# A change to a kernel

A Trainium2 kernel in Tile for eight cores. Each change is traced through the code before it is run; then its result is given, and at the end why.

## The inputs

From the reference program:

~~~python
D_MODEL = 1024
BATCH = 1
SEQ = 1024
DEPTH = 2
D_MIX = D_MODEL
DN_HEADS = 4
DN_HEAD_DIM = 128
DN_WIDTH = DN_HEADS * DN_HEAD_DIM
DN_CONV = 4
CHUNK = 64
SC_WIDTH = D_MIX - DN_WIDTH
SC_GROUPS = 4
SC_GROUP_DIM = SC_WIDTH // SC_GROUPS
SC_CONV = 3
D_FF = ((8 * D_MODEL + 3 * 256 - 1) // (3 * 256)) * 256
W_IN_COLS = 4 * DN_WIDTH + 2 * DN_HEADS + 3 * SC_WIDTH
EPS = 1e-6
kernel_name = 'hybrid_gdn_shortconv_swiglu'
_drawn_inputs = setup_float32
def setup_float32(seed: int = 0) -> dict:
    key = jax.random.key(0)
    ks = jax.random.split(key, 16)
    f32 = jnp.float32
    def nrm(k, shape, scale):
        return jax.random.normal(k, shape, f32) * scale
    def gain(k, shape):
        return 1.0 + 0.02 * jax.random.normal(k, shape, f32)
    x = nrm(ks[0], (BATCH, SEQ, D_MODEL), 1.0)
    norm1_g = gain(ks[1], (DEPTH, D_MODEL))
    w_in = nrm(ks[2], (DEPTH, D_MODEL, W_IN_COLS), D_MODEL ** -0.5)
    dn_conv_w = nrm(ks[3], (DEPTH, DN_CONV, 3 * DN_WIDTH), DN_CONV ** -0.5)
    dn_a_log = jnp.log(jax.random.uniform(ks[4], (DEPTH, DN_HEADS), f32, 1.0, 16.0))
    dt = jnp.exp(jax.random.uniform(ks[5], (DEPTH, DN_HEADS), f32, math.log(1e-3), math.log(1e-1)))
    dn_dt_bias = dt + jnp.log(-jnp.expm1(-dt))
    dn_norm_g = gain(ks[6], (DEPTH, DN_HEAD_DIM))
    sc_conv_w = nrm(ks[7], (DEPTH, SC_CONV, SC_WIDTH), SC_CONV ** -0.5)
    sc_norm_g = gain(ks[8], (DEPTH, SC_WIDTH))
    w_out = nrm(ks[9], (DEPTH, D_MIX, D_MODEL), D_MIX ** -0.5)
    norm2_g = gain(ks[10], (DEPTH, D_MODEL))
    ffn_w_gate = nrm(ks[11], (DEPTH, D_MODEL, D_FF), D_MODEL ** -0.5)
    ffn_w_up = nrm(ks[12], (DEPTH, D_MODEL, D_FF), D_MODEL ** -0.5)
    ffn_w_down = nrm(ks[13], (DEPTH, D_FF, D_MODEL), D_FF ** -0.5)
    final_norm_g = gain(ks[14], (D_MODEL,))
    return {'x': x, 'norm1_g': norm1_g, 'w_in': w_in, 'dn_conv_w': dn_conv_w,
            'dn_a_log': dn_a_log, 'dn_dt_bias': dn_dt_bias, 'dn_norm_g': dn_norm_g,
            'sc_conv_w': sc_conv_w, 'sc_norm_g': sc_norm_g, 'w_out': w_out,
            'norm2_g': norm2_g, 'ffn_w_gate': ffn_w_gate, 'ffn_w_up': ffn_w_up,
            'ffn_w_down': ffn_w_down, 'final_norm_g': final_norm_g}
def setup_float32(seed=0):
    import zlib
    import numpy as np
    out = dict(_drawn_inputs(seed))
    spreads = {}
    factors = {'dn_norm_g': 5.197, 'sc_norm_g': 3.296, 'norm2_g': 3.07, 'final_norm_g': 2.871}
    for name, (base, spread) in spreads.items():
        noise = np.random.default_rng([zlib.crc32(name.encode()), seed]).standard_normal(out[name].shape)
        drawn = base * np.exp(spread * noise) if base else spread * noise
        out[name] = __import__('jax').numpy.asarray(drawn.astype(out[name].dtype))
    for name, factor in factors.items():
        out[name] = (out[name] * factor).astype(out[name].dtype)
    return out
def setup_inputs():
    return {k: jnp.asarray(v).astype(jnp.bfloat16) for k, v in setup_float32(0).items()}
~~~

## The kernel

This version passes the check below. Parts that the changes do not touch are left out, as marked.

~~~python
import contextlib
import math
import concourse.bass as bass
from concourse import mybir
from concourse.libnrt import PhysicalAddress, get_dma_mask_from_physical, logical_to_physical_core_id
G8 = [list(range(8))]
AF = mybir.ActivationFunctionType
ALU = mybir.AluOpType
F32 = mybir.dt.float32
BF = mybir.dt.bfloat16
EPS = 1e-6
ET = mybir.EngineType
def input_shard_spec():
    h4 = ("core_a", "core_b")
    a8 = ("core_a", "core_b", "hbm")
    return {
        "dn_a_log": (None, h4),
        "dn_dt_bias": (None, h4),
        "sc_conv_w": (None, None, h4),
        "sc_norm_g": (None, h4),
        "ffn_w_gate": (None, None, a8),
        "ffn_w_up": (None, None, a8),
        "ffn_w_down": (None, a8, None),
    }
T_K, T_Q, T_V, T_Z, T_GC, T_HV, T_GB = range(7)
FT = [(0, 128), (128, 128), (256, 96)]
def kernel(tc, ins, outs):
# ... lines 28 to 42 left out
    ):
        order.enter_context(tc.manual_schedule(engines={ET.PE, ET.Activation, ET.DVE, ET.Pool, ET.SP}))
        def ps(dtype=F32, cols=512, name="ps"):
            return pp.tile([128, cols], dtype, tag="ps", name=name)
        c_one = cp.tile([128, 1], F32, name="c_one")
        dve.memset(c_one[:], 1.0)
        warm = cp.tile([128, 1], F32, name="warm")
        x_bf = wp.tile([128, 1024], BF, name="x_bf", tag="xbf")
        parn = [cp.tile([128, 128], BF, name=f"parn{i}") for i in range(2)]
        dve.memset(parn[0][:], 0.0)
        dve.memset(parn[1][:], 0.0)
        par = cp.tile([128, 128], BF, name="par")
# ... lines 55 to 61 left out
        hs = cp.tile([128, 4], BF, name="hs")
        def load_params():
            h_pl = nc.gpsimd.partition_id() // 2
            pool.dma_start(out=par[0:24, :], in_=ins["dn_conv_w"][:, :, :].rearrange("l t (j w) -> (l t j) w", j=3)[:, bass.ds(h_pl * 128, 128)])
            pool.dma_start(out=par[24:30, :], in_=ins["sc_conv_w"][:, :, :].rearrange("l t c -> (l t) c"))
            pool.dma_start(out=par[30:32, :], in_=ins["dn_norm_g"][:, :])
            pool.dma_start(out=par[32:34, :], in_=ins["sc_norm_g"][:, :])
        offs = {T_K: 512, T_Q: 0, T_V: 1024, T_Z: 1536, T_GB: 2056, T_GC: 2568, T_HV: 3080}
        wab8 = [cp.tile([128, 8, 8], BF, name=f"wab8_{l}") for l in range(2)]
        def load_wab(l):
            nc.sync.dma_start(out=wab8[l][:], in_=ins["w_in"][l, :, 2048:2056].rearrange("(k p) c -> p k c", p=128))
        load_wab(0)
        def hold(t, src):
            if src is not None:
                nc.sync.dma_start(out=t, in_=src)
        def load_win(l, t, lo, hi):
            for i in range(lo, hi):
                nc.sync.dma_start(
                    out=t[:, :, i, :],
                    in_=ins["w_in"][l, :, bass.ds(h_sp * 128 + offs[i], 128)].rearrange("(k p) c -> p k c", p=128),
                )
        def win_tile(l):
            return cp.tile([128, 8, 7, 128], BF, name=f"win_{l}", tag="win")
        win = win_tile(0)
        load_win(0, win, 0, 3)
        def load_wout(l, after):
            t = cp.tile([128, 8, 1024], BF, name=f"wout_{l}", tag="wout")
            hold(t[0:1, 0, 0:1], after)
            nc.sync.dma_start(out=t[:], in_=ins["w_out"][l].rearrange("(k p) c -> p k c", p=128))
            return t
        def load_wgu(l, after):
            r = []
            for nm in ("gate", "up"):
                t = cp.tile([128, 8, 352], BF, name=f"w{nm}_{l}", tag="w" + nm)
                hold(t[0:1, 0, 0:1], after)
                nc.sync.dma_start(out=t[:], in_=ins["ffn_w_" + nm][l].rearrange("(k p) c -> p k c", p=128))
                r.append(t)
            return r
        def load_wd(l, after):
            t = cp.tile([128, 3, 1024], BF, name=f"wd_{l}", tag="wd")
            for m, (o, n) in enumerate(FT):
                hold(t[0:1, m, 0:1], after)
                nc.sync.dma_start(out=t[0:n, m, :], in_=ins["ffn_w_down"][l, o : o + n, :])
            return t
        def tri(name, op, base, cm, step, fill, on, dtype):
            t = cp.tile([128, 128], dtype, name=name)
            pool.memset(t[:], on)
            pool.affine_select(out=t[:], in_=t[:], pattern=[[step, 128]], compare_op=op, fill=fill,
                               base=base, channel_multiplier=cm)
            return t
        ident = tri("ident", ALU.is_equal, 0, 1, -1, 0.0, 1.0, BF)
        load_params()
        wab0 = [cp.tile([128, 8, 128], BF, name=f"wab_{l}") for l in range(2)]
        ones = cp.tile([128, 128], BF, name="ones")
        dve.memset(ones[:], 1.0)
        zeros = cp.tile([128, 512], BF, name="zeros")
        dve.memset(zeros[:], 0.0)
        onesm = cp.tile([128, 128], BF, name="onesm")
        dve.memset(onesm[:], 1.0 / 128)
        onese = cp.tile([128, 128], BF, name="onese")
        dve.memset(onese[:], EPS * 128)
        onef = cp.tile([128, 128], F32, name="onef")
        dve.memset(onef[:], 1.0)
        mhalf = cp.tile([128, 4], F32, name="mhalf")
        dve.memset(mhalf[:], -0.5)
        c_eps = cp.tile([128, 1], F32, name="c_eps")
        dve.memset(c_eps[:], EPS)
        c_oeps = cp.tile([128, 1], F32, name="c_oeps")
        dve.memset(c_oeps[:], EPS * 128 * EPS)
        par8 = cp.tile([128, 4, 2], F32, name="par8")
        dve.memset(par8[:, :, 0:1], 1.0)
        dve.memset(par8[:, :, 1:2], 0.0)
        first_half = cp.tile([128, 1], F32, name="first_half")
        dve.tensor_copy(first_half[:], par8[:].rearrange("p a b -> p (a b)")[:, bass.ds(pid_v, 1)])
        identF = cp.tile([128, 128], F32, name="identF")
        dve.tensor_copy(identF[:], ident[:])
        def per_g(shape, name):
            return [cp.tile(shape, BF, name=f"{name}{g}") for g in range(2)]
# ... lines 140 to 143 left out
        ysend = [cp.tile([128, 8, 8, 64], BF, name="ysend")] * 2
        yrecv = [cp.tile([128, 8, 8, 64], BF, name="yrecv")] * 2
        s_all = []
        for l in range(2):
            s_all.append(cp.tile([128, 9, 128], BF, name=f"s_all{l}"))
        osend = cp.tile([128, 2, 8, 64], BF, name="osend")
        orecv = cp.tile([128, 2, 8, 64], BF, name="orecv")
        for g in range(2):
            dve.memset(own8[g][:, :, :, 0:3], 0.0)
        def norm_sq(g):
            sq = rp.tile([128, 512], BF, name="sq", tag="sq")
            act.activation(sq[:], x[:, g].rearrange("p k t -> p (k t)"), AF.Square)
            return sq
        def norm_gain(g, col):
            xg = rp.tile([128, 8, 64], F32, name="xg", tag="xg")
            pool.tensor_tensor(xg[:], x[:, g], ncol[:, col : col + 8].unsqueeze(2).to_broadcast([128, 8, 64]), ALU.mult)
            return xg
        def norm_rows(sq):
            p = ps(cols=8, name="msc")
            for k in range(8):
                pe.matmul(p[0:64, 0:1], sq[:, 64 * k : 64 * k + 64], ones[:, 0:1], start=(k == 0), stop=(k == 7))
            m = rp.tile([64, 1], F32, name="ms", tag="ms")
            dve.tensor_scalar(m[:], p[0:64, 0:1], 1.0 / 1024, EPS, ALU.mult, ALU.add)
            return m
        def norm_dg(m):
            r = rp.tile([64, 1], F32, name="rstd", tag="rstd")
            pool.tensor_tensor(r[:], m[:], mhalf[0:64, 0:1], ALU.pow)
            dg = rp.tile([64, 64], F32, name="dg", tag="dg")
            dve.tensor_scalar_mul(dg[:], identF[0:64, 0:64], r[:])
            return dg
        def norm_bc(dg):
            rb = ps(cols=64, name="rb")
            pe.matmul(rb[:], onef[0:64, :], dg[:], start=True, stop=True)
            return lambda s: rb[:, 32 * s : 32 * s + 32]
        def norm_lnexp(sq):
            p = ps(cols=64, name="msb")
            for k in range(8):
                pe.matmul(p[:], ones[:], sq[:, 64 * k : 64 * k + 64], start=(k == 0), stop=(k == 7))
            r = rp.tile([128, 64], F32, name="nrs", tag="nrs")
            act.activation(r[:], p[:], AF.Abs_reciprocal_sqrt, scale=1.0 / 1024, bias=c_eps[:])
            return r[:]
        def bck(rb, lo, hi, n=8):
            return rb[:, lo:hi].unsqueeze(1).to_broadcast([128, n, hi - lo])
        def cpy(p, o, i):
            if p == 0:
                dve.tensor_copy(o, i)
            else:
                act.activation(o, i, AF.Copy)
        def prep_mix(g, xg, rb):
            ov = own8[g][:].rearrange("p (h s) k c -> p s h k c", s=2)
            for s in range(2):
                dve.tensor_tensor(ov[:, s, 0, :, 3:35], xg[:, :, 32 * s : 32 * s + 32], bck(rb(s), 0, 32), ALU.mult)
                if s and g:
                    dve.tensor_copy(ov[:, 1, 0, :, 0:3], ov[:, 0, 0, :, 32:35])
                act.activation(ov[:, s, 1], ov[:, s, 0], AF.Copy)
            for hh in range(2, 4):
                dve.tensor_copy(own8[g][:, 2 * hh : 2 * hh + 2], own8[g][:, 0:2])
        def a2a(cc, sem, dst, src, pat):
            inc = cc.remote_dma_broadcast_einops(dst, src, remote_sem=cc.sems[sem], rearrange=pat)
            cc.wait_inc(cc.sems[sem], inc, acquire=[dst])
        def send_own(cc, sem, g):
            a2a(cc, sem, hT1[g][:], own8[g][:], "R p S k f -> S p R k f")
        for l in range(2):
            dve.memset(wab0[l][:], 0.0)
        x = cp.tile([128, 2, 8, 64], F32, name="x")
        sq_t = wp.tile([128, 1024], BF, name="sq_t", tag="lg")
        ss = wp.tile([128, 1], F32, name="ss")
        act.activation(sq_t[:], x_bf[:], AF.Square, accum_out=ss[:])
        pcol = cp.tile([128, 34], F32, name="pcol")
        ncol = cp.tile([128, 40], F32, name="ncol")
# ... lines 214 to 217 left out
        rs0 = wp.tile([128, 1], F32, name="rs0")
# ... lines 219 to 225 left out
        def xT(i, g):
            return xTs[i][:].rearrange("p (k s g t) -> p k s g t", k=4, s=2, g=2)[:, :, :, g, :]
        def st(ap):
            return ap.rearrange("p k (s t) -> p k s t", s=2)
        def gain0(g):
            for i in range(2):
                dve.tensor_tensor(st(xg0s[g][:, 4 * i : 4 * i + 4]), xT(i, g),
                                  ncol[:, 4 * i : 4 * i + 4].unsqueeze(2).unsqueeze(3).to_broadcast([128, 4, 2, 32]), ALU.mult)
        def keep_warm0(n):
            p = ps(name="warmp")
            for i in range(n):
                pe.matmul(p[:], ones[:], zeros[:], start=True, stop=True)
        xg0s = [rp.tile([128, 8, 64], F32, name="xg", tag="xg") for g in range(2)]
        keep_warm0(2)
        gain0(0)
        dg0 = wp.tile([128, 128], F32, name="dg0")
# ... lines 242 to 262 left out
        def make_wab(l):
            t = wab0[l]
            for j in range(2):
                dve.tensor_copy(t[:, :, j : j + 1], wab8[l][:, :, bass.ds(h_v + 4 * j, 1)])
            wab.append(t)
        for l in range(2):
            diag.append(cp.tile([128, 15, 128], BF, name=f"diag_{l}"))
        def make_diag(l, lo=0, hi=15):
            for j in range(lo, hi):
                col = 12 * l + 3 * (j % 4) + (1, 0, 2)[j // 4] if j < 12 else 24 + 3 * l + j - 12
                dve.tensor_scalar(diag[l][:, j, :], ident[:], pcol[:, col : col + 1], 0.5 if j < 12 else 1.0, ALU.mult, ALU.mult)
        make_wab(0)
        dve.tensor_copy(pcol[:], parT2[:, 0:34])
        parT3 = ps(BF, 128, "parT3")
        pe.transpose(parT3[:], parn[1][:], ident[:])
        dve.tensor_copy(ncol[:, 16:40], parT3[:, 16:40])
        hsf = cp.tile([128, 4], F32, name="hsf")
        dve.tensor_copy(hsf[:], hs[:])
        nega = cp.tile([128, 2], F32, name="nega")
        act.preload_act_table_set("exp_and_others")
        act.activation(nega[:], hsf[:, 0:2], AF.Exp)
        dve.tensor_scalar_mul(nega[:], nega[:], -1.0)
        halfg = cp.tile([128, 2], F32, name="halfg")
        dve.tensor_scalar_mul(halfg[:], pcol[:, 30:32], 0.5)
        make_diag(0, 0, 4)
        Uf = tri("Uf", ALU.is_ge, 0, -1, 1, 0.0, 1.0, F32)
        SLf = tri("SLf", ALU.is_gt, 0, 1, -1, 0.0, 1.0, F32)
        SLb = tri("SLb", ALU.is_gt, 0, 1, -1, 0.0, 1.0, BF)
        for l in range(2):
            pool.memset(s_all[l][:, 0:1, :], 0.0)
        bdm = cp.tile([128, 128], BF, name="bdm")
        obm = cp.tile([128, 128], BF, name="obm")
        def make_masks():
            dve.memset(bdm[:], 0.0)
            for b in range(4):
                sl = slice(32 * b, 32 * b + 32)
                dve.memset(bdm[sl, sl], 1.0)
            dve.tensor_tensor(bdm[:], bdm[:], SLb[:], ALU.mult)
            dve.tensor_tensor(obm[:], SLb[:], bdm[:], ALU.subtract)
        def cs(c):
            return slice(128 * c, 128 * c + 128)
        def bcm(t, n):
            return t[:].unsqueeze(1).to_broadcast([128, n, 128])
        def c4(ap, n=4):
            return ap.rearrange("p (a b) -> p a b", a=n)
        class Mixer:
            def __init__(self, l, W):
                self.l, self.W = l, W
                self.bufs = {i: wp.tile([128, 515], BF, name=f"pb{i}", tag=f"pb{i}") for i in (T_K, T_Q, T_V, T_GC)}
                self.cv = wp.tile([128, 515], BF, name="cv", tag="cv")
                self.gbt = wp.tile([128, 512], BF, name="gbt", tag="gbt")
                self.zs = wp.tile([128, 512], BF, name="zs", tag="zs")
                self.abrow = [wp.tile([128, 256], F32, name=f"abrow{g}", tag=f"dargT_{g}") for g in range(2)]
                self.so = {i: [wp.tile([128, 256], BF, name=f"so{i}_{p}", tag=f"so{i}_{p}") for p in range(2)] for i in (T_K, T_Q, T_V)}
                self.yb = [wp.tile([128, 256], BF, name=f"yb{p}", tag=f"yb{p}") for p in range(2)]
                self.p = {}
            def mm(self, i, g, k0=0, k1=8):
                if k0 == 0:
                    self.p[i] = ps(name=f"proj{i}")
                p = self.p[i]
                for k in range(k0, k1):
                    lhs = wab[self.l][:, k, :] if i == 9 else self.W[:, k, i, :]
                    pe.matmul(p[:, 0:256].rearrange("p (r t) -> p r t", r=8), lhs, hT1[g][:, :, k, 3:35],
                              start=(k == 0), stop=(k == 7))
            def halos(self, tiles):
                self.h = ps(cols=32, name="halo")
                for n, i in enumerate(tiles):
                    for k in range(8):
                        pe.matmul(self.h[:, 4 * n : 4 * n + 3], self.W[:, k, i, :], hT1[1][:, 7, k, 0:3], start=(k == 0), stop=(k == 7))
                bufs = self.bufs
                for n, i in enumerate(tiles):
                    if i in bufs:
                        dve.tensor_copy(bufs[i][:, 0:3], self.h[:, 4 * n : 4 * n + 3])
                    else:
                        dve.tensor_tensor(self.cv[:, 0:3], self.h[:, 4 * n : 4 * n + 3], bufs[T_GC][:, 0:3], ALU.mult)
            def evac(self, i, g):
                bufs, p = self.bufs, self.p[i]
                sl = slice(256 * g, 256 * g + 256)
                bl = slice(3 + 256 * g, 259 + 256 * g)
                if i in (T_K, T_V):
                    dve.tensor_copy(bufs[i][:, bl], p[:, 0:256])
                elif i in (T_Q, T_GC):
                    act.activation(bufs[i][:, bl], p[:, 0:256], AF.Copy)
                elif i == T_HV:
                    dve.tensor_tensor(self.cv[:, bl], p[:, 0:256], bufs[T_GC][:, bl], ALU.mult)
                elif i == T_GB:
                    act.activation(self.gbt[:, sl], p[:, 0:256], AF.Copy)
                elif i == T_Z:
                    zt = rp.tile([128, 256], F32, name="zt", tag="zt")
                    act.activation(zt[:], p[:, 0:256], AF.Tanh, scale=0.5)
                    self.zfin = lambda: dve.scalar_tensor_tensor(self.zs[:, sl], zt[:], 1.0, p[:, 0:256], ALU.add, ALU.mult)
                    if g == 0:
                        self.zfin()
                elif i == 9:
                    cpy(g, self.abrow[g][:], p[:, 0:256])
            def proj(self, i, g):
                self.mm(i, g)
                self.evac(i, g)
            def conv(self, buf, off, taps, d0, p, lo, hi):
                c = ps(cols=256, name="conv")
                for j in range(taps):
                    b = off + j + 256 * p
                    pe.matmul(c[:, lo:hi], diag[self.l][:, d0 + j, :], buf[:, b + lo : b + hi], start=(j == 0), stop=(j == taps - 1))
                return c
            def silu(self, i, p, lo=0, hi=256):
                self.silu_b(i, p, self.silu_a(i, p, lo, hi), lo, hi)
            def silu_a(self, i, p, lo=0, hi=256):
                return self.conv(self.bufs[i], 0, 4, {T_K: 0, T_Q: 4, T_V: 8}[i], p, lo, hi)
            def silu_b(self, i, p, c, lo=0, hi=256):
                th = rp.tile([128, 256], F32, name="th", tag="th")
                act.activation(th[:, lo:hi], c[:, lo:hi], AF.Tanh)
                dve.scalar_tensor_tensor(self.so[i][p][:, lo:hi], th[:, lo:hi], 1.0, c[:, lo:hi], ALU.add, ALU.mult)
            def silu3(self, i):
                d0 = {T_K: 0, T_Q: 4, T_V: 8}[i]
                c = self.conv(self.bufs[i], 0, 4, d0, 0, 0, 3)
                m = rp.tile([128, 3], F32, name="m3", tag="m3")
                dve.tensor_scalar_max(m[:], c[:, 0:3], -40.0)
                act.activation(m[:], m[:], AF.Exp, scale=-2.0)
                act.activation(m[:], m[:], AF.Ln, bias=c_one[:])
                act.activation(m[:], m[:], AF.Exp, scale=-1.0)
                dve.scalar_tensor_tensor(self.so[i][0][:, 0:3], c[:, 0:3], 2.0, m[:], ALU.mult, ALU.mult)
            def short(self, p, lo=0, hi=256):
                c = self.conv(self.cv, 1, 3, 12, p, lo, hi)
                dve.tensor_tensor(self.yb[p][:, lo:hi], c[:, lo:hi], self.gbt[:, 256 * p + lo : 256 * p + hi], ALU.mult)
        def keep_warm(n):
            if n == 0:
                return
            p = ps(name="warmp")
            for i in range(n):
                pe.matmul(p[:], ident[:], diag[0][:, 0:4, :].rearrange("p a b -> p (a b)"), start=True, stop=True)
        order.close()
        order.enter_context(tc.manual_schedule(engines={ET.PE, ET.Activation, ET.DVE, ET.SP}))
        class Scal:
            def __init__(self, l, p):
                self.l, self.p = l, p
                def t(nm, n=2):
                    return wp.tile([128, n], F32, name=f"{nm}_{p}", tag=f"{nm}_{p}")
                self.av, self.aab, self.ae, self.g = t("av"), t("aab"), t("ae"), t("g")
                self.bcl, self.beta, self.rk2, self.rk, self.sV, self.sK, self.sA = (
                    t("bcl"), t("beta"), t("rk2"), t("rk"), t("sV"), t("sK"), t("sA"))
                self.cum, self.ecol, self.ssk = t("cum"), t("ecol", 6), t("ssk")
                def m(nm, dt=BF):
                    return wp.tile([128, 256], dt, name=f"{nm}_{p}", tag=f"{nm}_{p}")
                self.Dec, self.DecT, self.ecum = m("Dec"), m("DecT"), m("ecum")
                self.darg, self.dargT, self.cumr = m("darg", F32), m("dargT", F32), m("cumr", F32)
            def cols(self, abrow):
                self.abp = ps(cols=4, name="abp")
                for c in range(2):
                    pe.matmul(self.abp[:, 2 * c : 2 * c + 2], abrow[:, cs(c)], identF[:, 0:2], start=True, stop=True)
            def logs(self):
                a2 = self.abp[:].rearrange("p (a b) -> p a b", b=2)
                l = self.l
                dve.tensor_scalar_add(self.av[:], a2[:, :, 1], hsf[:, 2 + l : 3 + l])
                dve.scalar_tensor_tensor(self.aab[:], self.av[:], -1.0, self.av[:], ALU.mult, ALU.min)
                dve.tensor_scalar_max(self.bcl[:], a2[:, :, 0], -80.0)
                act.activation(self.ae[:], self.aab[:], AF.Exp)
                act.activation(self.ae[:], self.ae[:], AF.Ln, bias=c_one[:])
                act.activation(self.bcl[:], self.bcl[:], AF.Exp, scale=-1.0)
            def logs2(self):
                l = self.l
                dve.scalar_tensor_tensor(self.g[:], self.av[:], 0.0, self.ae[:], ALU.max, ALU.add)
                dve.tensor_scalar_mul(self.g[:], self.g[:], nega[:, l : l + 1])
                dve.tensor_scalar_add(self.bcl[:], self.bcl[:], 1.0)
                dve.reciprocal(self.beta[:], self.bcl[:])
            def cums(self):
                self.cps = ps(cols=8, name="cps")
                g = self.g
                pe.matmul(self.cps[:, 0:2], Uf[:], g[:], start=True, stop=True)
                pe.matmul(self.cps[:, 2:4], onef[:], g[:], start=True, stop=True)
                pe.matmul(self.cps[:, 4:6], SLf[:], g[:], start=True, stop=True)
                self.cump = ps(cols=256, name="cump")
                for c in range(2):
                    pe.matmul(self.cump[:, cs(c)], g[:, c : c + 1].to_broadcast([128, 128]), Uf[:], start=True, stop=True)
                dve.tensor_copy(self.cum[:], self.cps[:, 0:2])
                for c in range(2):
                    dve.tensor_scalar(self.darg[:, cs(c)], self.cump[:, cs(c)], self.cum[:, c : c + 1], 0.0, ALU.subtract, ALU.max)
            def decays(self):
                act.activation(self.ecol[:], self.cps[:, 0:6], AF.Exp)
                act.activation(self.Dec[:], self.darg[:], AF.Exp, scale=-1.0)
                act.activation(self.cumr[:], self.cump[:], AF.Copy)
            def decays2(self):
                for c in range(2):
                    pool.tensor_scalar(self.dargT[:, cs(c)], self.cumr[:, cs(c)], self.cum[:, c : c + 1], 0.0, ALU.subtract, ALU.min)
            def decays3(self):
                act.activation(self.ecum[:], self.cumr[:], AF.Exp)
                act.activation(self.DecT[:], self.dargT[:], AF.Exp)
                pool.affine_select(out=c4(self.DecT[:], 2), in_=c4(self.DecT[:], 2), pattern=[[0, 2], [1, 128]], compare_op=ALU.is_ge,
                                   fill=0.0, base=0, channel_multiplier=-1)
            def knorm(self, cks):
                dve.tensor_scalar_add(self.ssk[:], cks, EPS)
                dve.reciprocal(self.rk2[:], self.ssk[:])
                dve.scalar_tensor_tensor(self.sA[:], self.beta[:], -1.0, self.rk2[:], ALU.mult, ALU.mult)
                pool.tensor_tensor(self.rk[:], self.ssk[:], mhalf[:, 0:2], ALU.pow)
            def knorm2(self):
                dve.tensor_tensor(self.sK[:], self.sA[:], self.ecol[:, 0:2], ALU.mult)
                dve.tensor_tensor(self.sV[:], self.beta[:], self.rk[:], ALU.mult)
        def pr(p):
            return slice(256 * p, 256 * p + 256)
        def g0_steps(l, m):
            sc = Scal(l, 0)
            def s0():
                m.proj(9, 0)
            def s1():
                m.proj(T_K, 0)
            def s2():
                m.mm(T_Q, 0)
            def s3():
                m.mm(T_V, 0)
            def s4():
                m.evac(T_Q, 0)
                m.evac(T_V, 0)
                m.silu(T_K, 0, 3, 256)
                sc.cols(m.abrow[0])
                m.proj(T_Z, 0)
                m.silu(T_Q, 0, 3, 256)
                m.silu(T_V, 0, 3, 256)
                act.preload_act_table_set("natural_log_exp_and_others")
                sc.logs()
                sc.logs2()
                m.proj(T_GC, 0)
                m.proj(T_HV, 0)
            return sc, [s0, s1] if l == 0 else [s0, s1, s2, s3, s4]
        mx = Mixer(0, win)
        sc0, steps = g0_steps(0, mx)
        for f in steps:
            f()
        for l in range(2):
            proj, mm, evac = mx.proj, mx.mm, mx.evac
            sc1 = Scal(l, 1)
            scs = [sc0, sc1]
            kT, qT, vT = mx.so[T_K], mx.so[T_Q], mx.so[T_V]
            def two(name, shape=(128, 256), tag=None):
                return [wp.tile(list(shape), BF, name=f"{name}{p}", tag=f"{tag or name}{p}") for p in range(2)]
            At, ksq, Adt, Aot, Ad, ktok, Kd = two("At"), two("ksq"), two("Adt"), two("Aot"), two("Ad"), two("ktok"), two("Kd")
            Rr = two("Rr", (128, 2, 256))
            qsq, qdec, qkT = two("qsq"), two("qdec"), two("qkT")
            Gp, Xs, Xps, Ps, Pts = ([None, None] for _ in range(5))
            MMs, Mts, M2s, Rs, R1p = ([None, None] for _ in range(5))
            def tok(col):
                return col.unsqueeze(2).to_broadcast([128, 2, 128])
            def gram(p):
                act.activation(ksq[p][:], kT[p][:], AF.Square)
                Gp[p] = ps(cols=264, name="Gp")
                for c in range(2):
                    pe.matmul(Gp[p][:, cs(c)], kT[p][:, cs(c)], kT[p][:, cs(c)], start=(c == 0), stop=(c == 1))
                for c in range(2):
                    pe.matmul(Gp[p][:, 256 + c : 257 + c], ksq[p][:, cs(c)], ones[:, 0:1], start=(c == 0), stop=(c == 1))
            def adt(p):
                for c in range(2):
                    dve.scalar_tensor_tensor(At[p][:, cs(c)], Gp[p][:, cs(c)], scs[p].sA[:, c : c + 1], scs[p].Dec[:, cs(c)], ALU.mult, ALU.mult)
                dve.tensor_tensor(c4(Adt[p][:], 2), c4(At[p][:], 2), bcm(bdm, 2), ALU.mult)
                pool.tensor_tensor(c4(Aot[p][:], 2), c4(At[p][:], 2), bcm(obm, 2), ALU.mult)
            def solve_start(p):
                Ap = ps(BF, 256, "Ap")
                for c in range(2):
                    pe.transpose(Ap[:, cs(c)], Adt[p][:, cs(c)], ident[:])
                act.activation(Ad[p][:], Ap[:], AF.Copy)
                X = rp.tile([128, 256], BF, name="X", tag=f"X{p}")
                dve.tensor_tensor(c4(X[:], 2), c4(Ap[:], 2), bcm(ident, 2), ALU.add)
                Xs[p] = X
                Ps[p], Pts[p] = Ad[p][:], Adt[p][:]
            def solve_x0(p):
                Xps[p] = ps(cols=256, name="Xp")
                pe.matmul(Xps[p][:], ident[:], Xs[p][:], start=True, stop=True)
            nxtP = [None, None]
            def level(p, lev):
                Ptp = ps(cols=512 if p == 0 else 256, name="Ptp")
                last = lev == 3
                for c in range(2):
                    pe.matmul(Ptp[:, cs(c)], Ps[p][:, cs(c)], Pts[p][:, cs(c)], start=(c == 0), stop=(c == 1 and (last or p == 1)))
                PP = rp.tile([128, 512], BF, name="PP", tag=f"PP{p}")
                if p == 0:
                    if not last:
                        for c in range(2):
                            pe.matmul(Ptp[:, cs(2 + c)], Pts[p][:, cs(c)], Ps[p][:, cs(c)], start=False, stop=(c == 1))
                    w = 256 if last else 512
                    act.activation(PP[:, 0:w], Ptp[:, 0:w], AF.Copy)
                else:
                    act.activation(PP[:, 0:256], Ptp[:], AF.Copy)
                    if not last:
# ... lines 543 to 547 left out
            def xstep(p):
                PP = nxtP[p]
                Pts[p], Ps[p] = PP[:, 0:256], PP[:, 256:512]
                for c in range(2):
                    pe.matmul(Xps[p][:, cs(c)], Pts[p][:, cs(c)], Xs[p][:, cs(c)], start=False, stop=(c == 1), skip_group_check=True)
                X = rp.tile([128, 256], BF, name="X", tag=f"X{p}")
                cpy(p, X[:], Xps[p][:])
                Xs[p] = X
            def blocks(p):
# ... lines 557 to 561 left out
                M = wp.tile([128, 256], BF, name="M", tag=f"M{p}")
                Mt = wp.tile([128, 256], BF, name="Mt", tag=f"Mt{p}")
# ... lines 564 to 570 left out
            def evR(p):
                Rs[p] = [rp.tile([128, 256], BF, name="R", tag=f"R{p}{c}") for c in range(2)]
                for c in range(2):
                    cpy(c, Rs[p][c][:], R1p[p][c][:])
            def rstep(p, mats):
                for c in range(2):
                    pe.matmul(R1p[p][c][:], mats[p][:, cs(c)], Rs[p][c][:], start=False, stop=True, skip_group_check=True)
                evR(p)
            def square(p):
                M2p = ps(cols=256, name="M2p")
                for c in range(2):
                    pe.matmul(M2p[:, cs(c)], Mts[p][:, cs(c)], MMs[p][:, cs(c)], start=(c == 0), stop=(c == 1))
                M2s[p] = wp.tile([128, 256], BF, name="M2", tag=f"M2{p}")
                cpy(1, M2s[p][:], M2p[:])
            def ktrans(p):
                kp = ps(BF, 256, "kp")
                for c in range(2):
                    pe.transpose(kp[:, cs(c)], kT[p][:, cs(c)], ident[:])
                act.activation(ktok[p][:], kp[:], AF.Copy)
                dve.tensor_tensor(scs[p].sK[:], scs[p].sA[:], scs[p].ecol[:, 0:2], ALU.mult)
                pool.tensor_tensor(Rr[p][:, :, 128:256], c4(ktok[p][:], 2), tok(scs[p].sK[:]), ALU.mult)
                pool.tensor_tensor(c4(Kd[p][:], 2), c4(ktok[p][:], 2), tok(scs[p].ecol[:, 4:6]), ALU.mult)
            def vtrans(p):
                vp = ps(BF, 256, "vp")
                for c in range(2):
                    pe.transpose(vp[:, cs(c)], vT[p][:, cs(c)], ident[:])
                dve.tensor_tensor(scs[p].sV[:], scs[p].beta[:], scs[p].rk[:], ALU.mult)
                dve.tensor_tensor(Rr[p][:, :, 0:128], c4(vp[:], 2), tok(scs[p].sV[:]), ALU.mult)
            def qk(p):
                QKp = ps(cols=256, name="QKp")
                for c in range(2):
                    pe.matmul(QKp[:, cs(c)], kT[p][:, cs(c)], qT[p][:, cs(c)], start=(c == 0), stop=(c == 1))
                dve.tensor_tensor(qkT[p][:], QKp[:], scs[p].DecT[:], ALU.mult)
                pool.tensor_tensor(qdec[p][:], qT[p][:], scs[p].ecum[:], ALU.mult)
                pool.tensor_tensor(qsq[p][:], qT[p][:], qT[p][:], ALU.mult)
            def half(i, lo, g=1):
                mm(i, g, lo, lo + 4)
                if lo:
                    evac(i, g)
            units = [lambda: half(T_GB, 0, 0), lambda: half(T_GB, 4, 0), lambda: half(T_V, 0), lambda: half(T_V, 4),
                     lambda: mx.silu(T_V, 1), lambda: vtrans(1), lambda: half(T_Q, 0), lambda: half(T_Q, 4), lambda: mx.silu(T_Q, 1),
                     lambda: mx.short(0), lambda: half(T_GC, 0), lambda: half(T_GC, 4), lambda: half(T_HV, 0), lambda: half(T_HV, 4),
                     lambda: half(T_GB, 0), lambda: half(T_GB, 4), lambda: mx.short(1), lambda: half(T_Z, 0), lambda: half(T_Z, 4)]
            extra = []
            if l == 0:
                for i in (T_Q, T_V, T_GC, T_HV):
                    extra += [lambda i=i: half(i, 0, 0), lambda i=i: half(i, 4, 0)]
                extra += [lambda: mx.silu(T_V, 0, 3, 256), lambda: mx.silu(T_Q, 0, 3, 256), lambda: half(T_Z, 0, 0), lambda: half(T_Z, 4, 0)]
            def more(n=1):
                for _ in range(min(n, len(extra))):
                    extra.pop(0)()
            def fill(n=1):
                for _ in range(n):
                    units.pop(0)()
            xch = contextlib.ExitStack()
            cc = xch.enter_context(tc.collective(
                replica_groups=G8, shared_outs=[s_all[l][:, 1:9, :], orecv[:], hTF[0][:], hTF[1][:]], sems=8))
            mx.halos([T_K])
            mm(9, 1)
            if l == 0:
                sc0.cols(mx.abrow[0])
                mx.silu(T_K, 0)
                act.preload_act_table_set("natural_log_exp_and_others")
                evac(9, 1)
                sc0.logs()
                sc0.logs2()
                more(2)
            else:
                mx.silu3(T_K)
                evac(9, 1)
            sc0.cums()
            gram(0)
            more(1)
            sc0.decays()
            mm(T_K, 1, 0, 4)
            sc1.cols(mx.abrow[1])
            mm(T_K, 1, 4, 8)
            more(1)
            if l == 0:
                make_masks()
            scs[0].knorm(Gp[0][:, 256:258])
            sc1.logs()
            act.preload_act_table_set("exp_and_others")
            evac(T_K, 1)
            adt(0)
            sc0.decays2()
            sc1.logs2()
            fill()
            more(1)
            c1 = mx.silu_a(T_K, 1)
            if l == 0:
                make_diag(0, 4, 15)
            solve_start(0)
            more(1)
            fill()
            mx.silu_b(T_K, 1, c1)
            sc1.cums()
            gram(1)
            act.activation(sc1.ecol[:], sc1.cps[:, 0:6], AF.Exp)
            more(1)
            solve_x0(0)
            sc0.decays3()
            act.activation(sc1.Dec[:], sc1.darg[:], AF.Exp, scale=-1.0)
            level(0, 0)
            scs[1].knorm(Gp[1][:, 256:258])
            more(1)
            fill(2)
            xstep(0)
            adt(1)
            act.activation(sc1.cumr[:], sc1.cump[:], AF.Copy)
            level(0, 1)
            more(1)
            fill()
            ktrans(0)
            xstep(0)
            level(0, 2)
            more(1)
            fill()
            solve_start(1)
            more(len(extra))
            mx.halos([T_Q, T_V, T_GC, T_HV])
            solve_x0(1)
            level(1, 0)
            fill()
            xstep(0)
            level(0, 3)
            mx.silu(T_V, 0, 0, 3)
            fill()
            xstep(1)
            xstep(0)
            vtrans(0)
            level(1, 1)
            fill()
            blocks(0)
            fill()
            xstep(1)
            level(1, 2)
            ktrans(1)
            square(0)
            rstep(0, MMs)
            fill()
            xstep(1)
            level(1, 3)
            sc1.decays2()
            rstep(0, M2s)
            fill()
            xstep(1)
            mx.silu(T_Q, 0, 0, 3)
            fill()
            blocks(1)
            fill()
            sc1.decays3()
            Mn = wp.tile([128, 512], BF, name="Mn", tag="Mn")
            Qt = two("Qt")
            QP = wp.tile([128, 4, 256], BF, name="QP", tag="actT1")
            def u(c):
                return Rs[c // 2][c % 2][:, 0:128]
            def w_(c):
                return Rs[c // 2][c % 2][:, 128:256]
            def trans(p):
                Mnp = ps(cols=256, name="Mnp")
                for c in range(2):
                    pe.matmul(Mnp[:, cs(c)], w_(2 * p + c), Kd[p][:, cs(c)], start=(c == 0), stop=(c == 1))
                for c in range(2):
                    dve.scalar_tensor_tensor(Mn[:, cs(2 * p + c)], ident[:], scs[p].ecol[:, 2 + c : 3 + c], Mnp[:, cs(c)], ALU.mult, ALU.add)
            def state(n):
                kd = Kd[n // 2][:, cs(n % 2)]
                w = 128 if n == 3 else 256
                st = ps(cols=w, name="st")
                if n == 0:
                    pe.matmul(st[:, 0:128], kd, u(0), start=True, stop=False)
                    pe.matmul(st[:, 128:256], Mn[:, cs(0)], ident[:], start=False, stop=True)
                else:
                    pe.matmul(st[:], Mn[:, cs(n)], QP[:, n, 0:w], start=True, stop=False)
                    pe.matmul(st[:, 0:128], kd, u(n), start=False, stop=True)
# ... lines 746 to 750 left out
            rstep(1, MMs)
            fill(2)
            state(0)
            qk(0)
            rstep(1, M2s)
            fill()
            state(1)
            trans(1)
            qk(1)
            fill()
            ysq, yg = two("ysq", tag="Ad"), two("yg")
            act.activation(ysq[1][:], mx.yb[1][:], AF.Square)
            act.activation(yg[0][:], mx.yb[0][:], AF.Copy, scale=pcol[:, 32 + l : 33 + l])
            pool.tensor_scalar_mul(yg[1][:], mx.yb[1][:], pcol[:, 32 + l : 33 + l])
            state(2)
            fill()
            st = state(3)
            S4 = wp.tile([128, 128], BF, name="S4", tag="S4")
            dve.tensor_scalar_mul(S4[:], st[:], first_half[:])
            pool.tensor_tensor(ysq[0][:], mx.yb[0][:], mx.yb[0][:], ALU.mult)
            inc = cc.remote_dma_broadcast_einops(s_all[l][:, 1:9, :], S4[:], remote_sem=cc.sems[0], repeat="R p f -> S p R f")
            cc.wait_inc(cc.sems[0], inc, acquire=[s_all[l][:, 1:9, :]])
            fill(len(units))
            act.preload_act_table_set("abs_reciprocal_sqrt_and_small")
            Qtp = [None, None]
            for p in range(2):
# ... lines 777 to 781 left out
            def wx(i, g):
                return c4(wo[i, g][:])
            def residual(i):
                pe.matmul(wx(i, 0), identF[:], x[:, 0, 4 * i : 4 * i + 4], start=True, stop=False, skip_group_check=True)
            residual(0)
            PQ = two("PQ", tag="ktok")
# ... lines 788 to 792 left out
            rsy = wp.tile([128, 512], BF, name="rsy", tag="rsy")
# ... lines 794 to 805 left out
            def grt(ap):
                return ap.rearrange("p (r t) -> p r t", r=8)
            Ssel = wp.tile([128, 1, 128], BF, name="Ssel", tag="Ssel")
# ... lines 809 to 813 left out
            for g in range(2):
                gs = slice(32 * g, 32 * g + 32)
                dve.tensor_tensor(osend[:, 1, :, gs], grt(yg[g][:]), grt(rsy[:, pr(g)]), ALU.mult)
            mx.zfin()
            a2a(cc, 1, orecv[:, 1], osend[:, 1], "R p S f -> S p R f")
            residual(1)
            for p in range(2):
                act.activation(osq[p][:], op[p][:], AF.Square)
                pe.matmul(msp[p][:], onesm[:], osq[p][:], start=False, stop=True)
                dve.scalar_tensor_tensor(oz[p][:], op[p][:], halfg[:, l : l + 1], mx.zs[:, pr(p)], ALU.mult, ALU.mult)
            for p in range(2):
                act.activation(rs[p][:], msp[p][:], AF.Abs_reciprocal_sqrt, bias=c_oeps[:])
# ... lines 826 to 828 left out
            def wout_mm(gi, g, ii=range(2)):
                rv = orecv[:, gi].rearrange("p (h s) (g t) -> p h g s t", s=2, g=2)
                for i in ii:
                    for hh in range(4):
                        for k in range(4):
                            pe.matmul(wx(i, g)[:, k].rearrange("p (s t) -> p s t", s=2), wout[:, 4 * gi + hh, cs(4 * i + k)], rv[:, hh, g],
                                      start=(g == 1 and gi == 1 and hh == 0 and k == 0), stop=(gi == 0 and hh == 3 and k == 3), skip_group_check=True)
            keep_warm(1)
            wout_mm(1, 0)
            actT = [wp.tile([128, 3, 512], BF, name=f"actT{g}", tag=f"actT{g}") for g in range(2)]
            def gu_mm(g, m, wt, p, k0=0, k1=8):
                o, cnt = FT[m]
                for k in range(k0, k1):
                    pe.matmul(p[0:cnt, :].rearrange("p (r t) -> p r t", r=8), wt[:, k, o : o + cnt],
                              hTF[g][:, :, k, :], start=(k == 0), stop=(k == 7))
            def gu_first(k0, k1, ms=range(3)):
                for m in ms:
                    for wt, p in zip((wg, wu), gups[m]):
                        gu_mm(0, m, wt, p, k0, k1)
            for g in range(2):
                wout_mm(0, g)
                if g == 0:
                    for i in range(2):
                        wo[i, 1] = ps(cols=256, name="wop")
                    wout_mm(1, 1, (0,))
                else:
                    keep_warm(4)
                sq = rp.tile([128, 512], BF, name="sq", tag="sq")
                for i in range(2):
                    xs = x[:, g, 4 * i : 4 * i + 4] if g else wx(i, 0)
                    if g:
                        dve.tensor_tensor(xs, xs, wx(i, 1), ALU.add)
                    act.activation(sq[:, pr(i)].rearrange("p (k t) -> p k t", k=4), xs, AF.Square)
                xg = rp.tile([128, 8, 64], F32, name="xg", tag="xg")
# ... lines 863 to 884 left out
            def gu_act(g, m, gp, up):
                o, cnt = FT[m]
                sg = rp.tile([128, 512], BF, name="sg", tag="sg")
                act.activation(sg[0:cnt, :], gp[0:cnt, :], AF.Silu)
                dve.tensor_tensor(actT[g][0:cnt, m, :], up[0:cnt, :], sg[0:cnt, :], ALU.mult)
            def down(g, k0, k1):
                for k in range(k0, k1):
                    p = ps(name="dp")
                    for m, (o, cnt) in enumerate(FT):
                        pe.matmul(p[:], wd[0:cnt, m, cs(k)], actT[g][0:cnt, m, :], start=(m == 0), stop=(m == 2))
                    cpy(k % 2, ysend[g][:, :, k, :], p[:].rearrange("p (r t) -> p r t", r=8))
            def y_send(cc, sem, g, k0, k1):
                a2a(cc, sem, yrecv[g][:, :, k0:k1, :], ysend[g][:, :, k0:k1, :], "R p S k f -> S p R k f")
            def halves(t):
                return t[:].rearrange("p r k t -> p r (k t)").rearrange("p r (s k t) -> p r s k t", s=2, k=8)
            def down_half(s):
                yv = halves(ysend[1])
                for kp in range(4):
                    p = ps(name="dp")
                    for j in range(2):
                        for m, (o, cnt) in enumerate(FT):
                            av = actT[1][0:cnt, m, :].rearrange("p (r s t) -> p r s t", r=8, s=2)[:, :, s, :]
                            pe.matmul(p[:, pr(j)].rearrange("p (r t) -> p r t", r=8), wd[0:cnt, m, cs(2 * kp + j)], av,
                                      start=(j == 0 and m == 0), stop=(j == 1 and m == 2))
                    cpy(kp % 2, yv[:, :, s, 2 * kp : 2 * kp + 2, :], p[:].rearrange("p (j r t) -> p r j t", j=2, r=8))
            def y_send_half(cc, sem, s):
                n = slice(256 * s, 256 * s + 256)
                a2a(cc, sem, yrecv[1][:].rearrange("p r k t -> p r (k t)")[:, :, n], ysend[1][:].rearrange("p r k t -> p r (k t)")[:, :, n], "R p S f -> S p R f")
            def fold(g, k0, k1):
                n = 64 * (k1 - k0)
                p = ps(cols=n, name="yp")
                for r in range(8):
                    pe.matmul(p[:], ident[:], yrecv[g][:, r, k0:k1, :].rearrange("p k t -> p (k t)"), start=(r == 0), stop=(r == 7))
                xs = x[:, g, k0:k1, :].rearrange("p k t -> p (k t)")
                dve.tensor_tensor(xs, xs, p[:], ALU.add)
# ... lines 920 to 934 left out
            if l == 1:
                fo = wp.tile([128, 8, 64], BF, name="fo")
                fin = cp.tile([128, 8, 1024], BF, name="fin", tag="wout")
                fr = wp.tile([128, 1], F32, name="fr")
                rows = [slice(0, 64), slice(64, 96), slice(96, 128)]
                held = wp.tile([1, 1], BF, name="held")
            def to_tokens(rows, xt, sq):
                n = rows.stop - rows.start
                ms, p = ps(cols=8, name="fms"), [ps(BF, 512, "fT") for i in range(2)]
                for k in range(8):
                    pe.matmul(ms[rows, 0:1], sq[:, n * k : n * k + n], ones[:, 0:1], start=(k == 0), stop=(k == 7))
                for k in range(8):
                    pe.transpose(p[k // 4][rows, cs(k % 4)], xt[:, k, :], ident[:])
                return p, ms
            def normalize(rows, p, ms):
                if rows.start == 0:
                    dve.tensor_scalar(fr[rows], ms[rows, 0:1], 1.0 / 1024, EPS, ALU.mult, ALU.add)
                    pool.tensor_tensor(fr[rows], fr[rows], mhalf[rows, 0:1], ALU.pow)
                else:
                    act.activation(fr[rows], ms[rows, 0:1], AF.Abs_reciprocal_sqrt, scale=1.0 / 1024, bias=c_eps[rows])
                dve.tensor_scalar_mul(fin[rows, 0, 0:512], p[0][rows], fr[rows])
                act.activation(fin[rows, 0, 512:1024], p[1][rows], AF.Copy, scale=fr[rows])
            def write(q):
                g, s = q // 2, q % 2
                nc.sync.dma_start(
                    out=out[0, 512 * s + 256 * g : 512 * s + 256 * g + 256, :].rearrange("(r t) d -> t r d", t=32),
                    in_=fin[32 * q : 32 * q + 32],
                )
# ... lines 963 to 975 left out
            def write1():
                nc.sync.dma_start(out=held[:], in_=yrecv[1][0:1, 7, 7, 63:64])
                write(1)
            order.close()
            order.enter_context(tc.manual_schedule(engines={ET.PE, ET.Activation, ET.DVE, ET.Pool, ET.SP}))
            for m in range(3):
# ... lines 982 to 990 left out
                if m == 1:
                    sq = rp.tile([128, 512], BF, name="sq", tag="sq")
# ... lines 993 to 1002 left out
            def step(n=1):
                for _ in range(min(n, len(nxt))):
                    nxt.pop(0)()
            ypc = [yrecv[1][:, :, 0:4, :], yrecv[1][:, :, 4:6, :], yrecv[1][:, :, 6:8, :]]
            if l == 0:
                dg = norm_dg(ms0)
                with tc.collective(replica_groups=G8, shared_outs=[hT1[0][:], hT1[1][:], *ypc], sems=5) as cc:
# ... lines 1010 to 1024 left out
                    sq = rp.tile([128, 512], BF, name="sq", tag="sq")
                    xg1 = rp.tile([128, 8, 64], F32, name="xg", tag="xg")
# ... lines 1027 to 1041 left out
            else:
                yv = [yrecv[1][:].rearrange("p r k t -> p r (k t)")[:, :, 256 * i : 256 * i + 256] for i in range(2)]
                with tc.collective(replica_groups=G8, shared_outs=[*yv, *[fin[q, 1:8] for q in rows]], sems=5) as cc:
# ... lines 1045 to 1051 left out
                    for i in range(2):
                        fx = wp.tile([128, 8, 32], BF, name=f"fx{i}")
                        sq = rp.tile([128, 256], BF, name="sq", tag="sq")
# ... lines 1055 to 1066 left out
~~~

## The check

Each version is built for the chip and then run in the instruction-level simulator with its race detector on. The run must end, and the outputs must be finite and agree with the reference within bounds. A version can fail by a data race, a semaphore race, a deadlock, NaN or inf, wrong values, a read of memory that it has not written, or a refusal by the build. The simulator fills memory that was never written with NaN and refuses most reads of bytes that still belong to an earlier tile. Tile gives a tile its slot at its first write; tiles of one tag take their slots in the order in which the code first writes them, while other ready work may be reordered; a deadlock over slots is found when the kernel is built.

## Change 1, to the kernel above

~~~diff
--- before.py
+++ after.py
@@ -279,12 +279,11 @@
         hsf = cp.tile([128, 4], F32, name="hsf")
         dve.tensor_copy(hsf[:], hs[:])
         nega = cp.tile([128, 2], F32, name="nega")
-        act.preload_act_table_set("exp_and_others")
+        act.preload_act_table_set("natural_log_exp_and_others")
         act.activation(nega[:], hsf[:, 0:2], AF.Exp)
         dve.tensor_scalar_mul(nega[:], nega[:], -1.0)
         halfg = cp.tile([128, 2], F32, name="halfg")
         dve.tensor_scalar_mul(halfg[:], pcol[:, 30:32], 0.5)
-        make_diag(0, 0, 4)
         Uf = tri("Uf", ALU.is_ge, 0, -1, 1, 0.0, 1.0, F32)
         SLf = tri("SLf", ALU.is_gt, 0, 1, -1, 0.0, 1.0, F32)
         SLb = tri("SLb", ALU.is_gt, 0, 1, -1, 0.0, 1.0, BF)
@@ -481,11 +480,9 @@
                 sc.logs2()
                 m.proj(T_GC, 0)
                 m.proj(T_HV, 0)
-            return sc, [s0, s1] if l == 0 else [s0, s1, s2, s3, s4]
+            return sc, [s0, s1, s2, s3, s4]
         mx = Mixer(0, win)
-        sc0, steps = g0_steps(0, mx)
-        for f in steps:
-            f()
+        sc0 = Scal(0, 0)
         for l in range(2):
             proj, mm, evac = mx.proj, mx.mm, mx.evac
             sc1 = Scal(l, 1)
@@ -625,44 +622,61 @@
             xch = contextlib.ExitStack()
             cc = xch.enter_context(tc.collective(
                 replica_groups=G8, shared_outs=[s_all[l][:, 1:9, :], orecv[:], hTF[0][:], hTF[1][:]], sems=8))
-            mx.halos([T_K])
-            mm(9, 1)
             if l == 0:
+                proj(9, 0)
+                make_diag(0, 0, 4)
+                mm(T_K, 0)
                 sc0.cols(mx.abrow[0])
-                mx.silu(T_K, 0)
-                act.preload_act_table_set("natural_log_exp_and_others")
+                evac(T_K, 0)
+                mx.halos([T_K])
+                sc0.logs()
+                mm(9, 1)
+                c0 = mx.silu_a(T_K, 0)
                 evac(9, 1)
-                sc0.logs()
                 sc0.logs2()
-                more(2)
+                more(1)
+                sc1.cols(mx.abrow[1])
+                sc0.cums()
+                sc1.logs()
+                sc1.logs2()
+                sc0.decays()
+                make_diag(0, 4, 15)
+                act.preload_act_table_set("exp_and_others")
+                more(1)
+                mm(T_K, 1)
+                mx.silu_b(T_K, 0, c0)
+                evac(T_K, 1)
+                more(1)
+                gram(0)
+                scs[0].knorm(Gp[0][:, 256:258])
+                make_masks()
+                c1 = mx.silu_a(T_K, 1)
+                adt(0)
+                sc0.decays2()
+                more(1)
+                solve_start(0)
             else:
+                mx.halos([T_K])
+                mm(9, 1)
                 mx.silu3(T_K)
                 evac(9, 1)
-            sc0.cums()
-            gram(0)
-            more(1)
-            sc0.decays()
-            mm(T_K, 1, 0, 4)
-            sc1.cols(mx.abrow[1])
-            mm(T_K, 1, 4, 8)
-            more(1)
-            if l == 0:
-                make_masks()
-            scs[0].knorm(Gp[0][:, 256:258])
-            sc1.logs()
-            act.preload_act_table_set("exp_and_others")
-            evac(T_K, 1)
-            adt(0)
-            sc0.decays2()
-            sc1.logs2()
-            fill()
-            more(1)
-            c1 = mx.silu_a(T_K, 1)
-            if l == 0:
-                make_diag(0, 4, 15)
-            solve_start(0)
-            more(1)
-            fill()
+                sc0.cums()
+                gram(0)
+                sc0.decays()
+                mm(T_K, 1, 0, 4)
+                sc1.cols(mx.abrow[1])
+                mm(T_K, 1, 4, 8)
+                scs[0].knorm(Gp[0][:, 256:258])
+                sc1.logs()
+                act.preload_act_table_set("exp_and_others")
+                evac(T_K, 1)
+                adt(0)
+                sc0.decays2()
+                sc1.logs2()
+                fill()
+                c1 = mx.silu_a(T_K, 1)
+                solve_start(0)
+                fill()
             mx.silu_b(T_K, 1, c1)
             sc1.cums()
             gram(1)
~~~

### Trace

1. The diff, hunk by hunk.
- Hunk 1: the preload before `nega` becomes `natural_log_exp_and_others`, and `make_diag(0, 0, 4)` leaves the prologue. Touches the ACT table and `diag[0][:, 0:4]`.
- Hunk 2: `g0_steps` always returns five steps. For layer 0 only `sc0 = Scal(0, 0)` is built and no step runs.
- Hunk 3: the layer 0 opening is rewritten inside the loop: projections 9 and T_K, `cols`, `logs`, `silu_a`/`silu_b`, `cums`, `decays`, masks, `gram`, `adt` and `solve_start`, with tag `ps`, `abrow`, `so`, `diag`, `bdm`, `obm`. Layer 1 keeps its old calls without `more` and the `l == 0` parts. The two `fill()` calls of this stretch now stand in the `else` branch only.

2. Table sets. `nega` needs `AF.Exp`. The Trainium skill's ScalarE page says that `natural_log_exp_and_others` holds both exp and ln. ACT then meets `sc0.logs()` (Exp, Ln, Exp), `sc1.logs()` and `sc0.decays()` (Exp, Copy) before `act.preload_act_table_set("exp_and_others")`. `silu_b` with `AF.Tanh` comes after that preload. The first two `more(1)` calls are `half(T_Q, 0, 0)` and `half(T_Q, 4, 0)`, whose evacuation is a Copy. No function is met outside its set.

3. Who writes the operands of the new layer 0 opening?
- `proj(9, 0)` creates `p[9]` and `evac(9, 0)` copies it to `abrow[0]`. `mm(9, 1)` replaces `p[9]` only later, so the dictionary entry is not lost.
- `mm(T_K, 0)` is followed by `evac(T_K, 0)`, which fills `bufs[T_K]` columns 3 to 258. `mx.halos([T_K])` fills columns 0 to 2. `silu_a(T_K, 0)` with lo=0 and hi=256 reads columns 0 to 258 over taps 0 to 3. All are written, and `make_diag(0, 0, 4)` stands before.
- `evac(9, 1)` precedes `sc1.cols(mx.abrow[1])`, and `mm(T_K, 1)` comes after `evac(T_K, 0)`.
- `gram(0)` reads `so[T_K][0]`, which `mx.silu_b(T_K, 0, c0)` writes over all 256 columns.
- `knorm` reads `beta` from `sc0.logs2()`. `adt(0)` reads `Dec` from `sc0.decays()` and the masks from `make_masks()`, which is called before it.
These reads close on the printed order.

4. Could the PSUM slots of tag `ps` lock? The stretch from `c0` to `silu_b` holds the most: `c0`, the open T_Q projection, `abp1`, `cps`, `cump`, and T_K group 1, six tiles. `abp0` is freed by `sc0.logs()`, the halo tile by its DVE copy and projection 9 by `evac(9, 1)`, all issued before. The pool's `bufs` is in an omitted line. With one full bank each, the PSUM page's eight banks cover six live tiles. No cycle shows: the readers that free earlier tiles are issued ahead of the allocations that need them.

5. `abrow` and `dargT` share tags `dargT_0` and `dargT_1`. `sc0.cols` reads `abrow[0]` before `sc0.decays2()` first writes `dargT`, and `sc1.cols` stands before `sc1.decays2()`. That order is right.

6. The removed `fill()` calls. `units` has 19 entries, numbered from 1: 1 and 2 T_GB group 0; 3 and 4 T_V; 5 `silu(T_V, 1)`; 6 `vtrans(1)`; 7 and 8 T_Q; 9 `silu(T_Q, 1)`; 10 `short(0)`; 11 and 12 T_GC; 13 and 14 T_HV; 15 and 16 T_GB; 17 `short(1)`; 18 and 19 T_Z. How far has the list run at each use?
Before the change, running totals were:
- opening 2; after `knorm(1)`, `fill(2)` gives 4; after `level(0, 1)` 5; after `level(0, 2)` 6;
- after `level(1, 0)` 7; after `silu(T_V, 0, 0, 3)` 8; after `level(1, 1)` 9; after `blocks(0)` 10;
- after `rstep(0, MMs)` 11; after `rstep(0, M2s)` 12; after `silu(T_Q, 0, 0, 3)` 13; after `blocks(1)` 14;
- after `rstep(1, MMs)`, `fill(2)` gives 16; after `rstep(1, M2s)` 17; after `qk(1)` 18; after `state(2)` 19.
The printed calls use exactly 19. `fill` does `units.pop(0)()` without a guard, so an extra call in an omitted line would have popped an empty list in the passing version. The omitted lines 746 to 750 therefore hold no `fill`.

7. Layer 0 after the change: the opening contributes 0, so each total is two lower. `more` pops `extra`, never `units`.
- At `blocks(1)` the total is 11; unit 6, `vtrans(1)`, has run.
- At `qk(1)` it is 15; unit 9, which writes `qT[1]`, has run.
- At unit 5, the T_V group 0 evacuation from `extra` is done, since `more(len(extra))` runs when only units 1 to 4 have been popped.
- After `qk(1)` the `fill()` brings the total to 16: the last unit run is `half(T_GB, 4)`.
Next in the code is `act.activation(ysq[1][:], mx.yb[1][:], AF.Square)`. Who has written `mx.yb[1]`? Only `short(1)`, through `self.yb[p][:, lo:hi]`. That is unit 17, and unit 17 has not been popped.

8. Is there another writer, or an order that rescues the read? `yb` is made in `Mixer.__init__` as `wp.tile([128, 256], BF, name=f"yb{p}", ...)` with no memset. This is the first `Mixer`, so no earlier content under that name exists. `short(1)` is popped by the `fill()` after `state(2)`, later in the trace. A dependency runs from an earlier write to a later read, so the Square cannot wait for a write traced after it. ACT and DVE are also under `manual_schedule`, which keeps the written order on each engine, though not between the two. `pool.tensor_scalar_mul(yg[1][:], mx.yb[1][:], ...)` reads the same unwritten tile. `yg[0]` reads `yb[0]`, written by unit 10, and is sound.

9. Layer 1: the `else` branch keeps both `fill()` calls, so 18 units run before its `ysq[1]`, and `short(1)` is among them. `extra` is empty there, so the dropped `more` calls change nothing. The fault belongs to layer 0 alone.

10. The tail in layer 0: `fill()` after `state(2)` pops unit 17, and `fill(len(units))` pops 18 and 19 before `mx.zfin()`. Nothing remains unrun; only the order is wrong.

11. Weighing. Tables, PSUM slots and the new opening's operands show no fault. The read of `yb[1]` before its first write is certain on every schedule. The tile receives its slot only at its first write, so at the Square it has neither data nor a place. NaN or wrong values in `yg[1]` would only follow from that read. A refusal in the builder is a lesser possibility. The forecast is a read of memory that was never written.

Verdict before the run: it reads memory that it has not written, or goes out of bounds (chance of passing: 4 in 100).

### Result

The version read memory that it had not written, or went out of bounds.

~~~text
concourse.bass_interp.WorkerFailure: Worker process crashed during simulation: 1 (exit code 1), 4 (exit code 1)
Worker 1 raised RuntimeError: Attempt to read data for sbuf tensor yb1_332 (id: 83) accessed memory that's uninitialized
(The other workers' errors are in this exception's `raised`, and on stderr.)
~~~

## Trying a fix

Steps 7 and 8 found this fault: the message's `yb1_332` is the `mx.yb[1]` of layer 0, read before `short(1)`, unit 17 of `units`, has run. The repair must supply at least one of the two dropped pops; restoring both returns every later total to its old value.

~~~diff
--- before.py
+++ after.py
@@ -656,4 +656,5 @@
                 more(1)
                 solve_start(0)
+                fill(2)
             else:
                 mx.halos([T_K])
~~~

`fill(2)` runs both T_GB halves of group 0, so 18 units precede `ysq[1]`, unit 17 among them, and the total of 19 still holds. The projection needs one more `ps` tile beside `c1` and `Ap`; its Copy fits the active table set and frees it before `silu_b`. T_V and T_Q of group 0 are evacuated before their group 1 units. A fault in the new opening that the crash hid remains the main risk, and a small one. Chance of passing: 90 in 100.

The patched version passed the check.

The run confirms the cause and shows that nothing behind the crash fails this check; the patched version was not run on a chip. The patch cures the fault. It gives up having T_GB of group 0 out of layer 0's opening; the rest of the change stays. "The repair must supply at least one of the two dropped pops" is too strong: the reads could also be moved below the `fill()` after `state(2)`.

## Why change 1 failed

The deciding rule comes from the code: popping a unit is what emits its instructions, so a later pop cannot feed an earlier read. Before the change the two pops of the opening protected layer 0, as they still do layer 1. A chip would be harmed too (not run): the code would square and scale stale SBUF bytes, and `yg[1]` goes into `osend`.

The trace in hindsight. The forecast was right. Step 7 decided it, and recounted, the totals in steps 6 and 7 hold. Step 4 is false in "six tiles" as a count of what the printed order keeps open: the last reads of `abp1`, `cps` and `cump`, and the evacuation of T_Q, all stand before `mm(T_K, 1)` opens its tile. That order gives at most five open: `c0`, T_Q, `abp1`, `cps`, `cump`. A sixth slot can be held only while such a reader, already issued, lags behind PE. Step 4 also rested on the left-out pool size. The result settles step 11's doubt about a builder refusal, since the program was built and simulated. Step 11's "nor a place" went too far for the same reason: the built read addressed memory of the tile, and what that memory lacked was data. Step 6 inferred, soundly, that the left-out lines 746 to 750 pop no unit, because `units.pop(0)()` has no guard; the pass of the patched version agrees with that count.

To carry over. When a change moves or removes calls that pop work from a shared list, recount the pops up to each fixed read, separately for each branch, and confirm that the unit writing that buffer has already been popped.
